# Two modulated layers: gated decay mixing, attention, and mixture-of-experts

A Trainium2 kernel in Tile, and a series of changes to it. Each change is traced through the code, then its result is given.

The kernel streams weights by DMA into a `ring` of SBUF slots, splits most dense weights into F32R high and low halves in `whl` tiles, and forms each product of such split weights with three TensorE matmuls in `mm3`. PSUM is two pools of four banks, `bankA` and `bankB`, and a tile takes its bank at its first write. The start section works in four column groups q: it sums the modulation for the group into `sc` and `sh`, transposes the matching columns of `xt`, writes the modulated activations into `ph` and `pl_`, and accumulates the first three head projections over k into `banks[h]`. There TensorE instructions are pinned to program order and `SEQ` interleaves the modulation of group q with the dense blocks of group q - 1. Later parts compute gates, decay, attention and the expert layers, with semaphores derived from the tile accesses in traced order.

## The inputs

The reference program's inputs, by name, type and shape:

~~~text
x: float32 [1, 256, 1024]
c: float32 [1, 1024]
w_ada: float32 [1024, 14336]
b_ada: float32 [14336]
ln_g: float32 [2, 2, 1024]
ln_b: float32 [2, 2, 1024]
a_w_in: float32 [1, 1024, 4096]
a_conv_w: float32 [1, 4, 2048]
a_conv_b: float32 [1, 2048]
a_wq: float32 [1, 4, 512, 512]
a_wk: float32 [1, 4, 512, 512]
a_wv: float32 [1, 4, 512, 512]
a_w_if: float32 [1, 2048, 8]
a_b_if: float32 [1, 8]
a_gn_g: float32 [1, 2048]
a_skip: float32 [1, 2048]
a_w_out: float32 [1, 2048, 1024]
b_w_kv: float32 [1024, 2048]
b_wq: float32 [1, 1024, 1024]
b_wo: float32 [1, 1024, 1024]
moe_w_router: float32 [1024, 16]
moe_b_router: float32 [16]
moe_w_gate: float32 [2, 16, 1024, 512]
moe_w_up: float32 [2, 16, 1024, 512]
moe_w_down: float32 [2, 16, 512, 1024]
~~~

## The kernel

This version passes the check below. Parts that the changes do not touch are left out, as marked.

~~~python
from collections import deque
from contextlib import ExitStack
from types import SimpleNamespace
import numpy as np
import concourse.bass as bass
import concourse.tile as tile
from concourse import mybir
F32 = mybir.dt.float32
F32R = mybir.dt.float32r
BF16 = mybir.dt.bfloat16
I32 = mybir.dt.int32
AF = mybir.ActivationFunctionType
OP = mybir.AluOpType
AX = mybir.AxisListType
PSUM = bass.MemoryType.PSUM
P = 128
D = 1024
S = 256
NT = S // P
KD = D // P
DI = 2048
KI = DI // P
NH = 4
DH = DI // NH
AH = 16
E = 16
NG = 4
F = 512
SLOTS = 64
ALPHA = (2.0 * 2) ** 0.25
EPS = 1e-5
RING = 10
RING2 = 11
EXTRA = 4
RATE = (0.9, 1.2, 1.0)
ON_PE = (2, 4, 12, 6)
WA = 3
WB = 3
AHEAD = 100
FIRST = 300
POOL_LO = 1000
QZ = 3
LO_TAGS = ("yh", "yl", "aT", "shared")
SMALL = 1
PIN = True
START = dict(p=(1, "P"), P=(0, "P"), v=(1, "V"), V=(0, "V"), g=(1, "G"), G=(0, "G"))
SEQ = "vdd1xPd0", "vdd1xPd0", "vdd1xPd0"
FILL = 8, 2, 8
LEAD = 0, 0
PE_ORDER = 1, 0, 4, 3, 2
LAST = (0, 256), (256, 256), (512, 256), (768, 256)
PAST = 8
AT = 2, 6
BACC = dict(dynamic_dma_scratch_size=1024)
BIG = 1e30
def _columns(groups):
    at, span, o = {}, [], 0
    for g, names in enumerate(groups):
        o0 = o
        for n, w in names:
            at[n] = (g, o - o0, w)
            o += w
        span.append((o0, o - o0))
    return at, span, o
PC, PC_SPAN, NPC = _columns(((("c", KD), ("bada", 112), ("lng", 32), ("lnb", 32), ("wr", KD * E), ("br", E)),
                             (("cb", KI), ("gn", KI), ("skip", KI), ("cw", 4 * KI), ("wif", KI * 8), ("bif", 2))))
CS, CS_SPAN, NCS = _columns(((("ident", P), ("sel4", 1), ("iota", SLOTS), ("selr", E)),
                             (("hide", S), ("before", P), ("self", 12)), (("dist", 384),)))
def constants():
# ... lines 70 to 72 left out
    def put(name, v):
        g, o, w = CS[name]
        o += CS_SPAN[g][0]
        a[:, o:o + w] = v
# ... lines 77 to 82 left out
    put("iota", np.arange(SLOTS)[None, :])
    put("sel4", p % 32 == 0)
    m = np.zeros((P, 12))
    for g in range(4):
# ... lines 87 to 96 left out
class Blocks:
    def __init__(self, parts):
        self.parts = parts
    def __getitem__(self, key):
        p, k, n = key
        size = self.parts[0].shape[1]
        i, j = (k, k + 1) if isinstance(k, int) else (k.start, k.stop)
        assert (j - 1) // size == i // size
        return self.parts[i // size][p, i % size if isinstance(k, int) else slice(i % size, (j - 1) % size + 1), n]
def body(tc, **aps):
    with ExitStack() as ctx:
        _body(ctx, tc, **aps)
def _body(ctx, tc, x, w_ada, a_w_in, a_wq, a_wk, a_wv, a_w_out, b_w_kv, b_wq, b_wo, moe_w_gate, moe_w_up,
          moe_w_down, pc, rows, cst, out):
    nc = tc.nc
    V, A, G = nc.vector, nc.scalar, nc.gpsimd
    pinned = [False]
    def ordered(f):
        def g(*a, **kw):
            ins = f(*a, **kw)
            return tc.keep_in_program_order(ins) if pinned[0] else ins
        return g
    T = SimpleNamespace(matmul=ordered(nc.tensor.matmul), transpose=ordered(nc.tensor.transpose))
    keep = ctx.enter_context(tc.tile_pool(name="keep", bufs=1))
    small = ctx.enter_context(tc.tile_pool(name="small", bufs=2))
    ring = ctx.enter_context(tc.tile_pool(name="ring", bufs=RING * 2))
    psA = ctx.enter_context(tc.tile_pool(name="psA", bufs=4, space=PSUM))
    psB = ctx.enter_context(tc.tile_pool(name="psB", bufs=4, space=PSUM))
    def bankA(name):
        return psA.tile([P, 512], F32, tag="A", name=name)
    def bankB(name):
        return psB.tile([P, 512], F32, tag="B", name=name)
    cs = {0: keep.tile([P, CS_SPAN[0][1]], F32, name="cs")}
    pk = {0: keep.tile([P, PC_SPAN[0][1]], F32, name="pk")}
    xt = keep.tile([P, NT, D], F32, name="xt")
    rw = keep.tile([P, P], F32, name="rw")
    G.memset(rw, 0.0)
    nc.sync.dma_start(pk[0][:, 0:KD], pc[:, 0:KD])
    def load_x(q):
        nc.sync.dma_start(xt[:, :, 256 * q:256 * q + 256], x[:, 256 * q:256 * q + 256].rearrange("(t p) d -> p t d", p=P))
    def C(name):
        g, o, w = CS[name]
        return cs[g][:, o:o + w]
    def K(name):
        g, o, w = PC[name]
        return pk[g][:, o:o + w]
    def load_group(pool, tiles, spans, src, g, queue=A):
        o, w = spans[g]
        tiles[g] = pool.tile([P, w], F32, name=f"group{len(tiles)}_{w}")
        queue.dma_start(tiles[g], src[:, o:o + w])
    ident = C("ident")
    more, plan = deque(), deque()
    work = []
    count = [0]
    def piece(name, src):
        count[0] += 1
        src = src.rearrange("(k p) n -> p k n", p=P)
        _, k, n = src.shape
        m = min(1024 // n, k)
        parts = []
        for i in range(k // m):
            pool = ring
            if plan and plan[0]:
                pool = more[0]
                more.rotate(-1)
            plan.rotate(-1)
            parts.append(pool.tile([P, m, n], F32, tag="w", name=f"{name}_{i}"))
            nc.sync.dma_start(parts[i], src[:, m * i:m * i + m, :])
        return Blocks(parts)
    def more_rings(stack, n, name, lead, side=None):
        new = [stack.enter_context(tc.tile_pool(name=f"{name}{i}", bufs=1, side=side, reuse_waits="tile")) for i in range(n)]
        more.extendleft(new if side is None else new[::-1])
        make_plan(lead)
        def end():
            for p in new:
                more.remove(p)
            make_plan(0)
        stack.callback(end)
    def make_plan(lead):
        plan.clear()
        if more:
            lead = min(lead, len(more) - 1)
            n, m = 2 * RING + len(more) - lead, len(more) - lead
            plan.extend([1] * lead + [(i + 1) * m // n - i * m // n for i in range(n)])
    def room(name, n):
        return [ring.tile([P, 1024], F32, tag="w", name=f"{name}{i}") for i in range(n)]
    def cols(w, j, name):
        v = [piece(f"{name}_{i}", w[512 * i:512 * i + 512, 512 * j:512 * j + 512]) for i in range(2)]
        return lambda k: v[k // 4][:, k % 4:k % 4 + 2, :]
    turn = [0]
    def split(pool, src, name, dst=None):
        if dst is None:
            dst = pool.tile([P, 2, 2, 512], F32R, tag="whl", name=name)
        turn[0] += 1
        with tc.high_priority(AHEAD):
            A.copy(dst[:, 0], src)
            (G if turn[0] % POOL_LO == 0 else V).tensor_tensor(dst[:, 1], src, dst[:, 0].bitcast(F32), op=OP.subtract)
        return [(dst[:, 0, i, :], dst[:, 1, i, :]) for i in range(2)]
    def split_to(hi, lo, src):
        A.copy(hi, src)
        V.tensor_tensor(lo, src, hi.bitcast(F32), op=OP.subtract)
    def mm3(ps, l, r, start, stop):
        T.matmul(ps, l[0], r[0], start=start, stop=False, skip_group_check=True)
        T.matmul(ps, l[0], r[1], start=False, stop=False, skip_group_check=True)
        T.matmul(ps, l[1], r[0], start=False, stop=stop, skip_group_check=True)
    def dense_cm(pool, w, ks, act, banks, name, part=None):
        for i in range(0, len(ks), 2):
            if part is not None and i not in part:
                continue
            pump()
            ws = split(pool, w(ks[i]), f"{name}{ks[i]}")
            for z in range(2):
                if z:
                    pump()
                hi, lo = ws[z]
                h, l = act(i + z)
                for c in range(4):
                    o = banks[c // 2][:, 256 * (c % 2):256 * (c % 2) + 256]
                    mm3(o, (hi[:, P * c:P * c + P], lo[:, P * c:P * c + P]), (h, l), i + z == 0 and c % 2 == 0, i + z == len(ks) - 1)
    def dense_tm(pool, w, ks, act, banks, name):
        for i in range(0, len(ks), 2):
            pump()
            ws = split(pool, w(ks[i]), f"{name}{ks[i]}")
            for z in range(2):
                if z:
                    pump()
                for t in range(NT):
                    mm3(banks[t], act(i + z, t), ws[z], i + z == 0, i + z == len(ks) - 1)
    mod = keep.tile([P, 14, KD], F32, name="mod")
    coef = keep.tile([P, 8, KD], F32, name="coef")
    csil = K("c")
    epsc = keep.tile([P, 1], F32, name="epsc")
    warm = keep.tile([P, 1], F32, name="warm")
    wr = keep.tile([P, KD * E + E], F32, name="wr")
    rb = keep.tile([P, 2 * E], F32, name="rb")
    G.memset(wr, 0.0)
    ones = keep.tile([P, 1], F32, name="ones")
    G.memset(ones, 1.0)
    A.activation(epsc, ones, AF.Silu)
    G.memset(epsc, EPS)
    A.activation(csil, csil, AF.Silu)
    gaterow = {}
    before = keep.tile([P, P], BF16, name="before")
    onesq = keep.tile([P, 1], BF16, name="onesq")
    G.memset(onesq, 1.0)
    def shared(name):
        return keep.tile([P, 512], F32, tag="shared", name=name)
    def is_gate(j):
        return j < 12 and j % 3 == 2
    def ada_load(j, hf, i):
        return piece(f"ada{j}_{hf}_{i}", w_ada[512 * i:512 * i + 512, D * j + 512 * hf:D * j + 512 * hf + 512])
    def ada_sum(j, hf, red, accs):
        ps = bankB(f"adaps{j}_{hf}")
        for z in range(2):
            o = ps[64 * hf + 32 * z:64 * hf + 32 * z + 32, 0:256]
            for q, a in enumerate(accs):
                T.matmul(o, red, a[:, 256 * z:256 * z + 256], start=(q == 0), stop=(q == len(accs) - 1 and not is_gate(j)))
            if is_gate(j):
                for y in range(2):
                    r = 64 + 8 * (j // 3) + 4 * hf + 2 * z + y
                    T.matmul(o[:, P * y:P * y + P], ident[:, r:r + 32], rw, start=False, stop=(y == 1))
        if not is_gate(j):
            mr = small.tile([P, 256], F32, tag="cv", name=f"mr{j}_{hf}")
        elif hf == 0:
            if j % 2 == 0:
                both = shared(f"mr{j}")
                gaterow[j], gaterow[j + 3] = both[:, 0:256], both[:, 256:512]
            mr = gaterow[j]
        else:
            mr = gaterow[j]
        q = slice(64 * hf, 64 * hf + 64)
        A.copy(mr[q, :], ps[q, 0:256])
        return mr
    def ada_columns(j, hf, mr):
        pt = bankB(f"adat{j}_{hf}")
        q = slice(64 * hf, 64 * hf + 64)
        for b in range(2):
            T.transpose(pt[:, 64 * b:64 * b + 64], mr[q, P * b:P * b + P], ident[q, q])
        k = 4 * hf
        V.tensor_tensor(mod[:, j, k:k + 4].rearrange("p (g b) -> p b g", b=2),
                        pt[:, 0:P].rearrange("p (b g z) -> p b g z", b=2, g=2)[:, :, :, 0],
                        K("bada")[:, 8 * j + k:8 * j + k + 4].rearrange("p (g b) -> p b g", b=2), op=OP.add)
    def ada_end(j, hf, red, accs, delay):
        mr = ada_sum(j, hf, red, accs)
        for _ in range(delay):
            yield 0
        if not is_gate(j):
            ada_columns(j, hf, mr)
    def ada_steps(j, hf, nacc=1, delay=8):
        acc = [work[0].tile([P, 512], F32, tag="adacc", name=f"adacc{j}_{hf}_{i}") for i in range(nacc)]
        for i in range(2):
            w = ada_load(j, hf, i)
            for k in range(4):
                n = 4 * i + k
                c = csil[:, n:n + 1]
                a = acc[n % nacc]
                if n < nacc:
# ... lines 294 to 300 left out
    def ada_pe(j, hf, delay=2):
# ... lines 302 to 307 left out
        pr = work[0].tile([P, 512], F32, tag="adacc", name=f"adapr{j}_{hf}")
# ... lines 309 to 313 left out
    def run_all(g):
        for _ in g:
            pass
# ... lines 317 to 319 left out
    def step(g):
        try:
            return next(g)
        except StopIteration:
            return None
    def pump():
        for p in list(tail):
            if step(p[1]) is None:
                tail.remove(p)
        rate[1] = min(rate[1] + rate[0], 4.0)
        while todo and rate[1] >= 1:
            r = step(todo[0][1])
            if r:
                rate[1] -= r
            else:
                tail.append(todo.popleft())
    def ada_all(js=range(14)):
        for q in (tail, todo):
            for p in [p for p in q if p[0] in js]:
                run_all(p[1])
                q.remove(p)
    def queue(js, r):
        rate[0] = r
        todo.extend((j, (ada_pe if j in ON_PE else ada_steps)(j, hf)) for j in js for hf in range(2))
    def gate_rows(j):
        gt = keep.tile([P, D], F32, tag="gate", name=f"gate{j}")
        for h in range(2):
            pg = bankB(f"adag{j}_{h}")
            for g in range(2):
                q = 2 * h + g
                T.matmul(pg[:, 256 * g:256 * g + 256], ident[:, 32 * q:32 * q + 1].to_broadcast([P, P]), gaterow[j],
                         start=True, stop=True)
            A.activation(gt[:, 512 * h:512 * h + 512], pg, AF.Identity, bias=ones)
        return gt
    def coefs(i, ln, jsh, ks=slice(0, KD)):
        sc = coef[:, 2 * i, :]
        sh = coef[:, 2 * i + 1, :]
# ... lines 357 to 364 left out
    def before_moe(layer):
# ... lines 366 to 370 left out
        t = small.tile([P, 2, KD, E], F32, tag="cv", name=f"wrt{layer}")
# ... lines 372 to 380 left out
    def ln_rows(ln, t, scale):
        for q in range(2):
            for h in range(2):
                A.activation(t[q][:, 512 * h:512 * h + 512], ln_bank(ln, q, h, bankB), AF.Copy, scale=scale)
        return t
    def ln_bank(ln, q, h, bank):
        pg = bank(f"lnps{ln}_{q}_{h}")
        for z in range(4):
            r = 32 * q + 8 * ln + 4 * h + z
            T.matmul(pg[:, P * z:P * z + P], ident[:, r:r + 1].to_broadcast([P, P]), rw, start=True, stop=True)
        return pg
    def transposed(src, name, k2):
        pt = bankB(f"{name}{k2}")
        for kk in range(2):
            k = 2 * k2 + kk
            for t in range(NT):
                T.transpose(pt[:, 256 * kk + P * t:256 * kk + P * t + P], src[:, t, P * k:P * k + P], ident)
        return pt
    def modulated(src, emit, name):
        for k2 in range(KD // 2):
            pt = transposed(src, name, k2)
            for kk in range(2):
                emit(2 * k2 + kk, pt[:, 256 * kk:256 * kk + 256], k2 % 2)
    def affine(dst, ps, sc, sh, k, odd):
        if odd:
            V.tensor_scalar(dst, ps, sc[:, k:k + 1], sh[:, k:k + 1], op0=OP.mult, op1=OP.add)
        else:
            A.activation(dst, ps, AF.Identity, bias=sh[:, k:k + 1], scale=sc[:, k:k + 1])
    def affine_split(hi, lo, sc, sh, nm):
        def emit(k, ps, odd):
            t = small.tile([P, S], F32, tag="cv", name=f"{nm}{k}")
            affine(t, ps, sc, sh, k, odd)
            split_to(hi[:, k, :], lo[:, k, :], t)
        return emit
    def preload(func):
        ins = A.activation(warm, epsc, func)
        tc.keep_in_program_order(ins)
        return ins.ins
    def rstd_of(dst, var):
        A.activation(dst, var, AF.Sqrt, bias=epsc)
        V.reciprocal(dst, dst)
    def add_gated(t, o, n, y, gate, name, dst=xt):
        c = slice(o, o + n)
        tmp = small.tile([P, 512], F32, tag="lntmp", name=f"lntmp{name}{t}{o}")[:, 0:n]
        V.tensor_tensor(tmp, y, gate[:, c], op=OP.mult)
        V.tensor_tensor(dst[:, t, c], dst[:, t, c], tmp, op=OP.add)
    def ln_stats(src, t, name):
        st = small.tile([P, 4, 6], F32, tag="lnst", name=f"lnst{name}{t}")
        mv = small.tile([P, 2], F32, tag="lnmv", name=f"lnmv{name}{t}")
        rs = small.tile([P, 1], F32, tag="lnrs", name=f"lnrs{name}{t}")
        for i in range(4):
            V.bn_stats(st[:, i, :], src[:, t, 256 * i:256 * i + 256])
        V.bn_aggr(mv, st)
        rstd_of(rs, mv[:, 1:2])
        return mv[:, 0:1], rs
    def normalise(src, t, st, on_act=False):
        if on_act:
            nb = small.tile([P, 1], F32, tag="lnnb", name=f"lnnb{count[0]}_{t}")
            V.scalar_tensor_tensor(nb, st[0], -1.0, st[1], op0=OP.mult, op1=OP.mult)
            return A.activation(xt[:, t, :], src[:, t, :], AF.Identity, bias=nb, scale=st[1])
        return V.tensor_scalar(xt[:, t, :], src[:, t, :], st[0], st[1], op0=OP.subtract, op1=OP.mult)
    def ln_affine(row):
        for t in range(NT):
            G.tensor_tensor(xt[:, t, :], xt[:, t, :], row[0], op=OP.mult)
            G.tensor_tensor(xt[:, t, :], xt[:, t, :], row[1], op=OP.add)
    actx = ExitStack()
    wsp = actx.enter_context(tc.tile_pool(name="wsp", bufs=WA))
    work.append(actx.enter_context(tc.tile_pool(name="worka", bufs=2)))
    pa = actx.enter_context(tc.tile_pool(name="pa", bufs=1))
    pe = actx.enter_context(tc.tile_pool(name="pe", bufs=1))
    ph = pe.tile([P, KD, S], F32R, tag="hh", name="hh")
    xc, vall = {}, {}
    for n in PE_ORDER:
        if n == 4:
            pl_ = pe.tile([P, KD, S], F32R, name="hl")
        else:
            xc[n] = pe.tile([P, 4, S], F32, tag=f"xc{n}", name=f"xc{n}")
            vall[n] = pe.tile([P, NT, DH], F32, tag=f"v{n}", name=f"v{n}")
    ptx = ExitStack()
    pt1 = ptx.enter_context(tc.tile_pool(name="pt", bufs=1, side="right"))
    sT = pe.tile([P, NH, 384], F32, name="sT")
    wif = pe.tile([P, KI, 32], F32, name="wif")
    G.memset(wif, 0.0)
    win = {}
    banks = [[(bankA, bankB)[h // 2](f"xm{h}_{i}") for i in range(2)] for h in range(3)]
    hact = lambda k: (ph[:, k, :], pl_[:, k, :])
    def xm_dense(h, w, banks, part):
        dense_cm(wsp, w, range(KD), hact, banks, f"win{h}_", part)
    sc, sh = coef[:, 0, :], mod[:, 0, :]
    def stay_warm(n, name):
        ps = bankB(f"warm{name}")
        for _ in range(n):
            tc.keep_in_program_order(T.matmul(ps, onesq.to_broadcast([P, P]), onesq.to_broadcast([P, 512]), start=True, stop=True))
    stay_warm(FILL[0], 0)
    def start_ada_load(q):
        for m in (1, 0):
            wada[m, q] = piece(f"ada{m}_{q}", w_ada[:, D * m + 256 * q:D * m + 256 * q + 256])
            if m and q == 0:
                nc.sync.dma_start(cs[0][:, 0:P + 1], cst[:, 0:P + 1])
                load_x(0)
                nc.sync.dma_start(pk[0][:, KD:], pc[:, KD:PC_SPAN[0][1]])
            elif m:
                load_x(q)
    def start_sum(q, m, eng):
        w = wada[m, q]
        if eng == "P":
            ps = bankB(f"adas{m}_{q}")
            acc = [work[0].tile([P, 256], F32, tag="adacc", name=f"adacs{m}_{q}")]
            for k in range(KD):
                g = 32 * (k % 4)
                T.matmul(ps[g:g + 32, 0:256], csil[:, k:k + 1].to_broadcast([P, 32]), w[:, k, :],
                         start=(k < 4), stop=(k >= 4), skip_group_check=True)
                if q == 0 and k % 4 == 3:
                    stay_warm(FILL[1], f"{m}{k}")
            with tc.high_priority(FIRST):
                A.copy(acc[0], ps[:, 0:256])
        else:
            e = V if eng == "V" else G
            two = work[0].tile([P, 2, 256], F32, tag="adacc", name=f"adacs{m}_{q}")
            acc = [two[:, 0], two[:, 1]]
            with tc.high_priority(FIRST):
                for k in range(KD):
                    a, c = acc[k % 2], csil[:, k:k + 1]
                    if k < 2:
                        e.tensor_scalar(a, w[:, k, :], c, 0.0, op0=OP.mult, op1=OP.add)
                    else:
                        e.scalar_tensor_tensor(a, w[:, k, :], c, a, op0=OP.mult, op1=OP.add)
        sums[m, q] = acc, C("sel4") if eng == "P" else ones
    def start_mod(q, m):
        acc, red = sums[m, q]
        pt = bankB(f"adat{m}_{q}")
        with tc.high_priority(FIRST):
            for b in range(2):
                for i, a in enumerate(acc):
                    T.matmul(pt[:, b:b + 1], a[:, P * b:P * b + P], red, start=(i == 0), stop=(i == len(acc) - 1))
            k = slice(2 * q, 2 * q + 2)
            if m:
                V.scalar_tensor_tensor(sc[:, k], pt[:, 0:2], 1.0, K("bada")[:, KD + 2 * q:KD + 2 * q + 2], op0=OP.add, op1=OP.add)
            else:
                V.tensor_tensor(sh[:, k], pt[:, 0:2], K("bada")[:, k], op=OP.add)
    def start_emit(q, tx):
        emit = affine_split(ph, pl_, sc, sh, "aff0_")
        if q == 0:
            stay_warm(FILL[2], "x")
        with tc.high_priority(FIRST):
            for kk in range(2):
                emit(2 * q + kk, tx[:, 256 * kk:256 * kk + 256], kk)
    def start_loads(q):
        for h in range(3):
            win[h, 2 * q] = piece(f"win{h}_{q}", a_w_in[256 * q:256 * q + 256, 512 * h:512 * h + 512])[:, 0:2, :]
        if q == 1:
            load_group(pa, pk, PC_SPAN, pc, 1, nc.sync)
            G.tensor_copy(wif[:, :, 0:8], K("wif").rearrange("p (k j) -> p k j", j=8))
            nc.sync.dma_start(cs[0][:, P + 1:], cst[:, P + 1:CS_SPAN[0][1]])
            load_group(pa, cs, CS_SPAN, cst, 1, nc.sync)
            nc.sync.dma_start(rw[0:96, :], rows)
            G.tensor_copy(before, C("before"))
    def start_dense(q, hs=range(3)):
        for h in hs:
            xm_dense(h, lambda k: win[h, k], banks[h], range(2 * q, 2 * q + 2))
            yield
    wada, sums = {}, {}
    start_ada_load(0)
    start_loads(0)
    pinned[0] = PIN
    for m in (1, 0):
        start_sum(0, m, "P")
        start_mod(0, m)
    start_emit(0, transposed(xt, "tx", 0))
    for q in range(1, 4):
        start_ada_load(q)
        start_loads(q)
        dense = start_dense(q - 1)
        for i, op in enumerate(SEQ[q - 1]):
            if op == "d":
                next(dense)
            elif op == "x":
                tx = transposed(xt, "tx", q)
            elif op in "01":
                start_mod(q, int(op))
                if op == "0":
                    start_emit(q, tx)
            else:
                m, eng = START[op]
                start_sum(q, m, eng)
        for _ in dense:
            pass
    pinned[0] = False
    for t in range(NT):
        G.tensor_scalar(xt[:, t, :], xt[:, t, :], ALPHA, 0.0, op0=OP.mult, op1=OP.add)
    def xm_part(h, banks=None):
        if banks is None:
            banks = [bankA(f"xm{h}_{i}") for i in range(2)]
            xm_dense(h, cols(a_w_in, h, f"win{h}"), banks, None)
        xm = pt1.tile([P, 4, 3 + S], F32, tag="xm", name=f"xm{h}")
        G.memset(xm[:, :, 0:3], 0.0)
        for i in range(2):
            A.copy(xm[:, 2 * i:2 * i + 2, 3:3 + S], banks[i].rearrange("p (a b) -> p a b", a=2))
        mh = pt1.tile([P, 4, S], F32R, tag="mh", name=f"mh{h}")
        ml = pt1.tile([P, 4, S], F32R, tag="ml", name=f"ml{h}")
        split_to(mh, ml, xm[:, :, 3:3 + S])
        cw = K("cw").rearrange("p (j k) -> p j k", j=4)
        cv = pa.tile([P, 4, S], F32, tag="q", name=f"cv{h}")
        for j in range(4):
            for c in range(4):
                n = 4 * h + c
                if j == 0:
                    A.activation(cv[:, c, :], xm[:, c, 0:S], AF.Identity, bias=K("cb")[:, n:n + 1], scale=cw[:, 0, n:n + 1])
                else:
                    V.scalar_tensor_tensor(cv[:, c, :], xm[:, c, j:j + S], cw[:, j, n:n + 1], cv[:, c, :], op0=OP.mult, op1=OP.add)
        A.activation(xc[h], cv, AF.Silu)
        ch = pa.tile([P, 4, S], F32R, tag="ch", name=f"ch{h}")
        cl = pt1.tile([P, 4, S], F32R, tag="cl", name=f"cl{h}")
        split_to(ch, cl, xc[h])
        return mh, ml, ch, cl
    def qkv_part(h, parts):
        mh, ml, ch, cl = parts
        wv, wq, wk = [(lambda v: lambda k: v[:, k:k + 2, :])(piece(f"w{n}{h}", w[h])) for n, w in (("v", a_wv), ("q", a_wq), ("k", a_wk))]
        banks = [bankA(f"v{h}_{t}") for t in range(NT)]
        dense_tm(wsp, wv, range(4), lambda k, t: (mh[:, k, P * t:P * t + P], ml[:, k, P * t:P * t + P]), banks, f"wv{h}_")
        for t in range(NT):
            A.copy(vall[h][:, t, :], banks[t])
        qT = pa.tile([P, 4, S], F32, tag="q", name=f"qT{h}")
        kT = pa.tile([P, 4, S], F32, tag="k", name=f"kT{h}")
        for nm, w, dst in (("q", wq, qT), ("k", wk, kT)):
            banks = [bankA(f"{nm}{h}_{i}") for i in range(2)]
            dense_cm(wsp, w, range(4), lambda k: (ch[:, k, :], cl[:, k, :]), banks, f"w{nm}{h}_")
            for i in range(2):
                pv = banks[i].rearrange("p (a b) -> p a b", a=2)
                A.copy(dst[:, 2 * i:2 * i + 2, :], pv)
        ps = bankB(f"sps{h}")
        for k in range(4):
# ... lines 613 to 616 left out
    def gates_part():
# ... lines 618 to 621 left out
        sif = pa.tile([P, S], F32, name="sif")
        V.tensor_copy(sif, pif[:, 0:S])
        pg2 = bankB("pgates")
        T.matmul(pg2[0:NH, 0:S], C("self")[:, 0:4], sif, start=True, stop=True)
        T.matmul(pg2[0:NH, S:2 * S], C("self")[:, 4:8], sif, start=True, stop=True)
        r1 = [small.tile([NH, 2, S], F32, tag="lntmp", name=f"grow{i}") for i in range(2)]
        gi, gf, ge, gu = [r1[i // 2][:, i % 2, :] for i in range(4)]
        gl, gd = [small.tile([NH, S], F32, tag="cv", name=f"growa{i}") for i in range(2)]
# ... lines 630 to 646 left out
        gM = pa.tile([P, S], F32, name="gM")
# ... lines 648 to 655 left out
        gcol = pa.tile([P, NT, 8], F32, name="gcol")
        V.tensor_copy(gcol, pcol[:, 0:16].rearrange("p (t j) -> p t j", t=2))
        return gM, gcol
    def decay_part(h, gM, gcol):
        hide = C("hide")
        pm = bankB(f"pm{h}")
        T.matmul(pm[:, 0:S], ident[:, h:h + 1].to_broadcast([P, P]), gM, start=True, stop=True)
        arg = small.tile([P, 384], F32, tag="lntmp", name=f"arg{h}")
        V.scalar_tensor_tensor(arg[:, 0:S], pm[:, 0:S], gcol[:, 0, h:h + 1], hide, op0=OP.subtract, op1=OP.max)
        V.scalar_tensor_tensor(arg[:, S:384], pm[:, P:S], gcol[:, 1, h:h + 1], hide[:, 0:P], op0=OP.subtract, op1=OP.max)
        A.activation(arg, arg, AF.Exp, scale=-1.0)
        V.tensor_tensor(sT[:, h, :], sT[:, h, :], arg, op=OP.mult)
    for _ in start_dense(3, range(1)):
        pass
    parts = xm_part(0, banks[0])
    for _ in start_dense(3, range(1, 3)):
        pass
    queue((2, 3, 4, 5, 12, 13, 6, 7), RATE[0])
    for h in range(1, NH):
        nxt = xm_part(h, banks[h] if h < 3 else None)
        qkv_part(h - 1, parts)
        parts = nxt
# ... lines 678 to 681 left out
    zs = {}
    def z_dense(h, part):
        if h not in zs:
            zs[h] = cols(a_w_in, 4 + h, f"wz{h}"), [(bankA if h < 2 else bankB)(f"z{h}_{i}") for i in range(2)]
        dense_cm(wsp, zs[h][0], range(KD), hact, zs[h][1], f"wz{h}_", part)
    def z_out(h):
        sz = pa.tile([P, 4, S], F32, tag=("q", "k")[h % 2], name=f"sz{h}")
        for i in range(2):
            A.activation(sz[:, 2 * i:2 * i + 2, :], zs[h][1][i].rearrange("p (a b) -> p a b", a=2), AF.Silu)
        return sz
    def z_part(h):
        z_dense(h, range(KD))
        return z_out(h)
# ... lines 695 to 699 left out
    for h in range(NH):
        T.matmul(pd[32 * h:32 * h + 32, 0:S], ones.to_broadcast([P, 32]), sT[:, h, 0:S], start=True, stop=False)
        T.matmul(pd[32 * h:32 * h + 32, P:S], ones.to_broadcast([P, 32]), sT[:, h, S:384], start=False, stop=True)
    dr = small.tile([P, S], F32, tag="cv", name="denrow")
    A.copy(dr, pd[:, 0:S])
    pdt = bankB("pdt")
    for t in range(NT):
        T.transpose(pdt[:, P * t:P * t + P], dr[:, P * t:P * t + P], ident)
    den = pa.tile([P, NT, NH], F32, name="den")
# ... lines 709 to 712 left out
    den2 = pa.tile([P, NT, NH], F32, name="den2")
    V.tensor_tensor(den2, den, den, op=OP.mult)
    def num_part(h):
        nums = []
        for t in range(NT):
            pn = bankB(f"num{h}_{t}")
            src = [(0, sT[:, h, P * t:P * t + P])] + ([(1, sT[:, h, S:384])] if t else [])
            for i, (s_, l) in enumerate(src):
                T.matmul(pn, l, vall[h][:, s_, :], start=(i == 0), stop=(i == len(src) - 1))
            nums.append(pn)
        mv = small.tile([P, NT, 2], F32, tag="gnmv", name=f"gnmv{h}")
        for t in range(NT):
            st = small.tile([P, 6], F32, tag="gnst", name=f"gnst{h}_{t}")
            V.bn_stats(st, nums[t])
            V.bn_aggr(mv[:, t, :], st)
        sg = small.tile([P, NT], F32, tag="sg", name=f"sg{h}")
# ... lines 729 to 731 left out
        hn = pa.tile([P, NT, DH], F32, tag="ch", name=f"hn{h}")
        nb = small.tile([P, NT], F32, tag="gnnb", name=f"gnnb{h}")
# ... lines 734 to 737 left out
    def act_part(h, hn):
        hl = []
        def room_for():
            for n in ("v", "xc"):
                hl.append(pe.tile([P, 4, S], F32R, tag=f"{n}{h % 2}", name=f"a{n}{h}"))
        def split_half(c2):
            c = slice(2 * c2, 2 * c2 + 2)
            split_to(hl[0][:, c, :], hl[1][:, c, :], sz[h][:, c, :])
        if h >= 2:
            room_for()
        for c2 in range(2):
# ... lines 749 to 753 left out
            for c in range(2):
                n = 4 * h + 2 * c2 + c
                u = small.tile([P, S], F32, tag="cv", name=f"u{n}")
# ... lines 757 to 767 left out
    def wout_load(h):
        return [piece(f"wout{h}_{hf}", a_w_out[512 * h:512 * h + 512, 512 * hf:512 * hf + 512]) for hf in range(2)]
    def wout_part(h, w, ahl):
        ws = {}
        late = pe.tile([P, 2, 2, 512], F32R, tag="hh", name="wlate") if h == 3 else None
# ... lines 773 to 802 left out
    def moe(layer, y, gate1, last):
        ln0 = 2 * layer
        jm = 6 * layer + 3
        with ExitStack() as mc:
            pm = mc.enter_context(tc.tile_pool(name=f"pm{layer}", bufs=1, reuse_waits="tile"))
            p2 = mc.enter_context(tc.tile_pool(name=f"pmd{layer}", bufs=2, reuse_waits="tile"))
# ... lines 809 to 811 left out
            xT = pm.tile([P, NT, KD, P], F32, tag="xe", name=f"xT{layer}")
            xh = pm.tile([P, NT, D], F32R, tag="acc", name=f"xh{layer}")
            xl = {(t, h): (keep if n == "shared" else pm).tile([P, 512], F32R, tag=n, name=f"xl{layer}_{t}{h}")
                  for (t, h), n in zip(((0, 0), (0, 1), (1, 0), (1, 1)), LO_TAGS)}
            lg = pm.tile([P, NT, E], F32, name=f"lg{layer}")
            for t in range(NT):
# ... lines 818 to 828 left out
                lr = small.tile([P, P], F32, tag="cv", name=f"lr{layer}_{t}")
# ... lines 830 to 836 left out
            def split_x(t):
                with tc.issue_after(end):
                    A.copy(xh[:, t, :], xt[:, t, :])
                for h in range(2):
                    c = slice(512 * h, 512 * h + 512)
                    G.tensor_tensor(xl[t, h], xt[:, t, c], xh[:, t, c].bitcast(F32), op=OP.subtract)
            split_x(0)
            def sm(nm, shape, dt=F32):
                return pm.tile([P] + shape, dt, name=f"{nm}_{layer}")
            def bc(t, n):
                return t.unsqueeze(len(t.shape)).to_broadcast(list(t.shape) + [n])
# ... lines 848 to 860 left out
            def losses(dst, s):
                for d, ge, lt in ((1, 0, 1), (2, 2, 2), (3, 1, 0)):
                    V.tensor_tensor(dst[:, :, d:4, ge], s[:, :, 0:4 - d], s[:, :, d:4], op=OP.is_ge)
                    V.tensor_tensor(dst[:, :, 0:4 - d, lt], s[:, :, 0:4 - d], s[:, :, d:4], op=OP.is_lt)
# ... lines 865 to 891 left out
            W = sm("W", [NT, E])
# ... lines 893 to 898 left out
            def onehot(q):
                oh = ohs[q] = pm.tile([P, NT, 4, SLOTS], F32R, tag="oh", name=f"onehot{layer}_{q}")
                for t in range(NT):
                    V.tensor_tensor(oh[:, t], bc(pos[:, t, 4 * q:4 * q + 4], SLOTS),
                                    C("iota").unsqueeze(1).to_broadcast([P, 4, SLOTS]), op=OP.is_equal)
# ... lines 904 to 912 left out
            def slots(t, e, n):
                return ohs[e // 4][:, t, e % 4:e % 4 + n, :].rearrange("p e s -> p (e s)")
            def gather(q):
                xe = pm.tile([P, KD, 256], F32, tag="xe", name=f"xe{layer}_{q}")
                for k2 in range(KD // 2):
                    if q:
                        hi = pm.tile([P, NT, S], F32R, tag=("yh", "aT")[k2 % 2], name=f"ghi{layer}_{q}{k2}")
                        lo = (small if k2 % 2 else pm).tile([P, NT, S], F32R, tag=("yl", "lntmp")[k2 % 2], name=f"glo{layer}_{q}{k2}")
# ... lines 921 to 938 left out
            def slots_T(b):
# ... lines 940 to 944 left out
                ohT[b] = p2.tile([P, S], F32R, tag="ohT", name=f"ohT{layer}_{b}")
# ... lines 946 to 948 left out
            def chunks(b):
                return ((0, 512), (512, 512)) if b < E // 2 - SMALL else LAST
# ... lines 951 to 956 left out
            ws = {}
            def load(b, part, ahead=0):
                n = max(i for i, (c, p, _) in enumerate(order) if (c, p) == (b, part)) + 1 + ahead
                for c, p, i in order[len(ws):n]:
# ... lines 961 to 967 left out
            def gate_up(b, xe, p, name, between=None, bank=bankA):
                ps = bank(f"{name}{layer}_{b}")
                for k in range(KD):
                    if between and k == KD // 2:
                        between()
                    for z in range(2):
                        T.matmul(ps[64 * z:64 * z + 64, :], xe[:, k, P * (b % 2) + 64 * z:P * (b % 2) + 64 * z + 64],
                                 ws[b, p, 2 * (k // 4) + z][:, k % 4, :], start=(k == 0), stop=(k == KD - 1))
                return ps
            def gated(b, pg):
                a = shared(f"a{layer}_{b}")
                A.activation(a, pg, AF.Silu)
                return a
            def up_part(b, xe, a):
                pu = gate_up(b, xe, 1, "pu")
                V.tensor_tensor(a, a, pu, op=OP.mult)
            def transposed_a(b, a, tag="aT"):
                pt = bankB(f"aT{layer}_{b}")
                for k in range(4):
                    T.transpose(pt[:, P * k:P * k + P], a[:, P * k:P * k + P], ident)
                aT = pm.tile([P, 4, P], F32, tag=tag, name=f"aT{layer}_{b}")
                A.copy(aT, pt.rearrange("p (k s) -> p k s", k=4))
                return aT
            def down(b, h, py, aT):
                for k in range(4):
                    for z in range(2):
                        T.matmul(py[64 * z:64 * z + 64, :], aT[:, k, 64 * z:64 * z + 64], ws[b, 2, 2 * h + z][:, k, :],
                                 start=(k == 0), stop=(k == 3))
# ... lines 996 to 1007 left out
            def outputs(b, h, py):
                o, w = chunks(b)[h]
                if b == last_b:
                    if not yg:
                        yg.append(pm.tile([P, D], F32, tag="xe", name=f"yg{layer}"))
# ... lines 1013 to 1015 left out
                yh, yl = [pm.tile([P, w], F32R, tag=n, name=f"{n}{layer}_{b}_{h}") for n in ("yh", "yl")]
# ... lines 1017 to 1030 left out
            def overflow():
                with tc.tile_pool(name=f"ov{layer}", bufs=1) as po_:
# ... lines 1033 to 1036 left out
                    def next_w():
                        turn[0] += 1
                        return wts[turn[0] % 4]
# ... lines 1040 to 1046 left out
                    cnt = po_.tile([P, 1], F32, name=f"ocnt{layer}")
                    V.memset(cnt, 0.0)
                    with tc.For_i(0, E, 1) as e:
                        sel = po_.tile([P, E], F32, name=f"osel{layer}")
                        wc = po_.tile([P, NT], F32, name=f"owc{layer}")
                        V.tensor_scalar(sel, C("iota")[:, 0:E], cnt, None, op0=OP.is_equal)
                        V.tensor_scalar(cnt, cnt, 1.0, None, op0=OP.add)
                        for t in range(NT):
                            s2 = po_.tile([P, E], F32, name=f"os2{layer}_{t}")
                            V.tensor_tensor(s2, W2[:, t, :], sel, op=OP.mult)
                            V.tensor_reduce(wc[:, t:t + 1], s2, axis=AX.X, op=OP.add)
                        for t in range(NT):
# ... lines 1059 to 1073 left out
                            for h in range(2):
# ... lines 1075 to 1081 left out
                                tmp = small.tile([P, 512], F32, tag="lntmp", name=f"oy{layer}_{t}{h}")
# ... lines 1083 to 1088 left out
            acc = pm.tile([P, NT, D], F32, tag="acc", name=f"acc{layer}")
# ... lines 1090 to 1095 left out
            def rest():
                n = nc.values_load(mxi[0:1, 0:1], min_val=0, max_val=S)
                with tc.If(n > SLOTS):
                    overflow()
# ... lines 1100 to 1137 left out
    wsp = bctx.enter_context(tc.tile_pool(name="wspb", bufs=WB, reuse_waits="tile"))
    pbh = bctx.enter_context(tc.tile_pool(name="pbh", bufs=1, reuse_waits="tile"))
    pb3 = bctx.enter_context(tc.tile_pool(name="pb3", bufs=3, reuse_waits="tile"))
    work[0] = bctx.enter_context(tc.tile_pool(name="workb", bufs=2, reuse_waits="tile"))
    pb = bctx.enter_context(tc.tile_pool(name="pb", bufs=1, reuse_waits="tile"))
    qh = pb.tile([P, KD, S], F32R, name="qh")
    ql = pb.tile([P, KD, S], F32R, name="ql")
    kh = pb.tile([P, KD, S], F32R, name="kh")
    kl = pb.tile([P, KD, S], F32R, name="kl")
# ... lines 1147 to 1149 left out
    kT = pbh.tile([P, KD, S], F32, tag="kT", name="bkT")
    vv = pbh.tile([P, NT, D], F32, tag="vv", name="bv")
    qzs = [pb.tile([P, 2, 2, S], F32, name=f"qz{i}") for i in range(QZ)]
# ... lines 1153 to 1157 left out
    def k_part(i):
        w = cols(b_w_kv, i, f"wk_{i}")
        banks = [bankA(f"bk{i}_{c}") for c in range(2)]
        dense_cm(wsp, w, range(KD), lambda k: (kh[:, k, :], kl[:, k, :]), banks, f"bk{i}_")
        for c in range(2):
            A.copy(kT[:, 4 * i + 2 * c:4 * i + 2 * c + 2, :], banks[c].rearrange("p (a b) -> p a b", a=2))
    def v_part(i):
        w = cols(b_w_kv, 2 + i, f"wv_{i}")
        banks = [bankA(f"bv{i}_{t}") for t in range(NT)]
        dense_tm(wsp, w, range(KD), lambda k, t: (kh[:, k, P * t:P * t + P], kl[:, k, P * t:P * t + P]), banks, f"bv{i}_")
        for t in range(NT):
            A.copy(vv[:, t, 512 * i:512 * i + 512], banks[t])
    def q_part(i):
        w = cols(b_wq, i, f"wq_{i}")
        banks = [bankA(f"bq{i}_{c}") for c in range(2)]
        dense_cm(wsp, w, range(KD), lambda k: (qh[:, k, :], ql[:, k, :]), banks, f"bq{i}_")
        for c2 in range(2):
            pv = banks[c2].rearrange("p (a b) -> p a b", a=2)
            qz = qzs[(2 * i + c2) % QZ]
            V.tensor_scalar(qz[0:64, 0], pv[0:64], 0.125, None, op0=OP.mult)
            V.tensor_scalar(qz[64:128, 1], pv[64:128], 0.125, None, op0=OP.mult)
    def scores(e):
        qz = qzs[(e // 2) % QZ]
        sb = pb3.tile([P, 2, 384], F32, tag="sb", name=f"sb{e}")
# ... lines 1182 to 1187 left out
        mx = small.tile([P, NT, 2], F32, tag="mx", name=f"mx{e}")
        sm_ = small.tile([P, NT, 2], F32, tag="smx", name=f"smx{e}")
# ... lines 1190 to 1198 left out
    def attend(e, sb):
        po = bankA(f"bo{e}")
        for par in range(2):
# ... lines 1202 to 1205 left out
            pT = work[0].tile([P, 384], F32, tag="pT", name=f"bpT{h}")
# ... lines 1207 to 1215 left out
    lnrow = pbh.tile([P, 2, D], F32, tag="oh", name="lnrow")
    ln_affine(ln_rows(1, [lnrow[:, q, :] for q in range(2)], ALPHA))
    oh_ = pbh.tile([P, KD, S], F32R, tag="oh", name="oh_")
    ol_ = pbh.tile([P, KD, S], F32R, name="ol_")
# ... lines 1220 to 1243 left out
    def wo_mm(t, hf, k, wp):
        mm3(yB[t][hf], (oh_[:, k, P * t:P * t + P], ol_[:, k, P * t:P * t + P]), wp, k == 0, k == KD - 1)
# ... lines 1246 to 1253 left out
    late = [pbh.tile([P, 2, 2, 512], F32R, tag=n, name=f"{n}_wo") for n in ("kT", "vv")]
# ... lines 1255 to 1267 left out
_BIG = ['x', 'w_ada', 'a_w_in', 'a_wq', 'a_wk', 'a_wv', 'a_w_out', 'b_w_kv', 'b_wq', 'b_wo', 'moe_w_gate', 'moe_w_up',
        'moe_w_down']
_OUT = (S, D)
# ... lines 1271 to 1287 left out
def kernel(**inputs):
# ... lines 1289 to 1293 left out
    for n, a in arr.items():
        feeds[f"in_{n}_dram"] = a
        args[n] = nc.dram_tensor(f"in_{n}_dram", a.shape, mybir.dt.from_np(a.dtype), kind="ExternalInput").ap()
    args["out"] = nc.dram_tensor("out_0_dram", _OUT, F32, kind="ExternalOutput").ap()
# ... lines 1298 to 1302 left out
~~~

## The check

Each version is built for the chip and then run in the instruction-level simulator with its race detector on. The run must end, and the outputs must be finite and agree with the reference within bounds. A version can fail by a data race (a PSUM bank conflict among them), a semaphore race, a deadlock, NaN or inf, wrong values, a read of memory that it has not written, or a refusal by the build. The simulator fills memory that was never written with NaN and refuses most reads of bytes that still belong to an earlier tile. Tile gives a tile its slot at its first write; tiles of one tag take their slots in the order in which the code first writes them, while other ready work may be reordered; a deadlock over slots is found when the kernel is built.

## Change 1, to the kernel above

~~~diff
--- before.py
+++ after.py
@@ -44,7 +44,7 @@
 SMALL = 1
 PIN = True
 START = dict(p=(1, "P"), P=(0, "P"), v=(1, "V"), V=(0, "V"), g=(1, "G"), G=(0, "G"))
-SEQ = "vdd1xPd0", "vdd1xPd0", "vdd1xPd0"
+SEQ = "vddd1xdPd0", "vddd1xdPd0", "vddd1xdPd0"
 FILL = 8, 2, 8
 LEAD = 0, 0
 PE_ORDER = 1, 0, 4, 3, 2
@@ -199,6 +199,10 @@
         T.matmul(ps, l[0], r[0], start=start, stop=False, skip_group_check=True)
         T.matmul(ps, l[0], r[1], start=False, stop=False, skip_group_check=True)
         T.matmul(ps, l[1], r[0], start=False, stop=stop, skip_group_check=True)
+    def block_cm(banks, w, act, start, stop):
+        for c in range(4):
+            o = banks[c // 2][:, 256 * (c % 2):256 * (c % 2) + 256]
+            mm3(o, tuple(v[:, P * c:P * c + P] for v in w), act, start and c % 2 == 0, stop)
     def dense_cm(pool, w, ks, act, banks, name, part=None):
         for i in range(0, len(ks), 2):
             if part is not None and i not in part:
@@ -208,11 +212,7 @@
             for z in range(2):
                 if z:
                     pump()
-                hi, lo = ws[z]
-                h, l = act(i + z)
-                for c in range(4):
-                    o = banks[c // 2][:, 256 * (c % 2):256 * (c % 2) + 256]
-                    mm3(o, (hi[:, P * c:P * c + P], lo[:, P * c:P * c + P]), (h, l), i + z == 0 and c % 2 == 0, i + z == len(ks) - 1)
+                block_cm(banks, ws[z], act(i + z), i + z == 0, i + z == len(ks) - 1)
     def dense_tm(pool, w, ks, act, banks, name):
         for i in range(0, len(ks), 2):
             pump()
@@ -464,8 +464,6 @@
     win = {}
     banks = [[(bankA, bankB)[h // 2](f"xm{h}_{i}") for i in range(2)] for h in range(3)]
     hact = lambda k: (ph[:, k, :], pl_[:, k, :])
-    def xm_dense(h, w, banks, part):
-        dense_cm(wsp, w, range(KD), hact, banks, f"win{h}_", part)
     sc, sh = coef[:, 0, :], mod[:, 0, :]
     def stay_warm(n, name):
         ps = bankB(f"warm{name}")
@@ -537,8 +535,11 @@
             G.tensor_copy(before, C("before"))
     def start_dense(q, hs=range(3)):
         for h in hs:
-            xm_dense(h, lambda k: win[h, k], banks[h], range(2 * q, 2 * q + 2))
-            yield
+            ws = split(wsp, win[h, 2 * q], f"win{h}_{2 * q}")
+            for z in range(2):
+                k = 2 * q + z
+                block_cm(banks[h], ws[z], hact(k), k == 0, k == KD - 1)
+                yield
     wada, sums = {}, {}
     start_ada_load(0)
     start_loads(0)
@@ -571,7 +572,7 @@
     def xm_part(h, banks=None):
         if banks is None:
             banks = [bankA(f"xm{h}_{i}") for i in range(2)]
-            xm_dense(h, cols(a_w_in, h, f"win{h}"), banks, None)
+            dense_cm(wsp, cols(a_w_in, h, f"win{h}"), range(KD), hact, banks, f"win{h}_")
         xm = pt1.tile([P, 4, 3 + S], F32, tag="xm", name=f"xm{h}")
         G.memset(xm[:, :, 0:3], 0.0)
         for i in range(2):
~~~

The change makes `start_dense` split its weights itself and yield after each k block, through a new `block_cm` that `dense_cm` also uses, and lengthens each `SEQ` string to match. Two things are to be checked: whether the new pinned order still lets every `bankB` and `whl` tile get its slot, and whether each bank of `banks[h]` is started only at k 0 and stopped only at `KD - 1`.

`start_dense` now yields 3 × 2 = 6 times and each `SEQ` string holds five `d`, so `for _ in dense:` runs the sixth block. In trip 1 the pinned first writes in `bankB` are `adat1_1`, `tx1`, `adas0_1`, `xm2_0`, `xm2_1`, `adat0_1`. `xm2_1` is the fifth and takes the slot of `adat1_1`, whose VectorE reader needs only its own matmuls. `adat0_1` takes that of `adas0_1`, freed by `A.copy(acc[0], ps[:, 0:256])`. Later trips keep the `xm2` pair and rotate the other two slots in the same way. `whl` has `WA = 3` slots, and the fourth split waits for the blocks of the first, which stand earlier in the pinned order. No wait points forward.

`k = 2 * q + z` covers 0 to 7 once over q 0 to 3, because every generator is drained. `start and c % 2 == 0` is true only at k 0 for c 0 and 2, the first half of each bank; c 1 and 3 then overwrite cleared bits. `k == KD - 1` stops every half at k 7.

Verdict: it passes the check.

Result: the version passed the check.

## Change 2, to the kernel above

~~~diff
--- before.py
+++ after.py
@@ -665,11 +665,9 @@
         V.scalar_tensor_tensor(arg[:, S:384], pm[:, P:S], gcol[:, 1, h:h + 1], hide[:, 0:P], op0=OP.subtract, op1=OP.max)
         A.activation(arg, arg, AF.Exp, scale=-1.0)
         V.tensor_tensor(sT[:, h, :], sT[:, h, :], arg, op=OP.mult)
-    for _ in start_dense(3, range(1)):
-        pass
+    start_dense(3, range(1))
     parts = xm_part(0, banks[0])
-    for _ in start_dense(3, range(1, 3)):
-        pass
+    start_dense(3, range(1, 3))
     queue((2, 3, 4, 5, 12, 13, 6, 7), RATE[0])
     for h in range(1, NH):
         nxt = xm_part(h, banks[h] if h < 3 else None)
~~~

The change replaces the two `for` loops over `start_dense(3, ...)` with bare calls of it. Two things are to be checked: whether the matmuls of k 6 and 7 are issued into `banks[h]` before `xm_part` copies those banks, and whether the `win[h, 6]` pieces are still consumed so that their `ring` slots pass on in order.

`start_dense` contains `yield`, so calling it returns a generator and runs no line of its body until something iterates it. The trips q = 1 to 3 build `start_dense(q - 1)` and drain it, which issues k 0 to 5 into `banks[0]` to `banks[2]`. The only calls with q = 3 are the two bare ones, whose objects are dropped. No matmul for k 6 or 7 is issued into those banks, and `xm_part(0, banks[0])` copies sums over six of the eight k blocks; heads 1 and 2 follow through `banks[h] if h < 3 else None`. Of these four projections only that of head 3 runs the whole `range(KD)`.

`start_loads(3)` still loads `win[0, 6]`, `win[1, 6]` and `win[2, 6]` into three `ring` slots that now have no reader. A tile's release waits for its accessors, here the DMA alone, so the slots pass on and nothing blocks.

The banks hold finite, written partial sums, so the kernel ends, but three of four heads lack a quarter of their contraction and the output is wrong.

Verdict: it gives wrong values.

Result: the version gave wrong values.

~~~text
output 0 (1, 256, 1024): relative error 6.585e-01 (under 2e-2 is asked for); farthest at (0, 0, 1018): -2.4531991481781006 for 1.4941813945770264
~~~

## Change 3, to the kernel above

~~~diff
--- before.py
+++ after.py
@@ -518,7 +518,8 @@
                 V.scalar_tensor_tensor(sc[:, k], pt[:, 0:2], 1.0, K("bada")[:, KD + 2 * q:KD + 2 * q + 2], op0=OP.add, op1=OP.add)
             else:
                 V.tensor_tensor(sh[:, k], pt[:, 0:2], K("bada")[:, k], op=OP.add)
-    def start_emit(q, tx):
+    def start_emit(q):
+        tx = transposed(xt, "tx", q)
         emit = affine_split(ph, pl_, sc, sh, "aff0_")
         if q == 0:
             stay_warm(FILL[2], "x")
@@ -546,7 +547,7 @@
     for m in (1, 0):
         start_sum(0, m, "P")
         start_mod(0, m)
-    start_emit(0, transposed(xt, "tx", 0))
+    start_emit(0)
     for q in range(1, 4):
         start_ada_load(q)
         start_loads(q)
@@ -555,11 +556,9 @@
             if op == "d":
                 next(dense)
             elif op == "x":
-                tx = transposed(xt, "tx", q)
+                start_emit(q)
             elif op in "01":
                 start_mod(q, int(op))
-                if op == "0":
-                    start_emit(q, tx)
             else:
                 m, eng = START[op]
                 start_sum(q, m, eng)
~~~

The change moves the `transposed` call into `start_emit` and calls `start_emit(q)` at the `x` step instead of after `start_mod(q, 0)`. Two things are to be checked: whether the `tx` bank and the other `bankB` tiles still get slots in the pinned order, and whether the columns of `sc` and `sh` that `affine` reads for this q are written before `start_emit` reads them.

In trip 1 the pinned first writes in `bankB` are `adat1_1`, `tx1`, `adas0_1`, `xm2_0`, `xm2_1`, `adat0_1`. `tx1` now has its readers traced directly after its transposes, before `adas0_1`, and `adas0_1` is freed by its `A.copy`. At `adat0_1` only the two `xm2` banks must stay, so on slot counts alone the four suffice.

`SEQ[0]` is `"vdd1xPd0"`. Step `1` writes `sc[:, 2:4]`; step `x` now calls `start_emit(1)`; step `0`, three steps later, is the first line that writes `sh[:, 2:4]`. `sh` is `mod[:, 0, :]`, and `mod` is a `keep` tile without a memset, in which `start_mod(0, 0)` has filled only columns 0 and 1 of that row.

`emit(2, ...)` reaches `A.activation(dst, ps, AF.Identity, bias=sh[:, k:k + 1], scale=sc[:, k:k + 1])` with k = 2, and `emit(3, ...)` reads column 3. The write of step `0` is traced later, so it is held behind these reads instead of feeding them. The shift is read from bytes of `mod` that nothing has written.

Verdict: it reads memory that it has not written, or goes out of bounds.

Result: the version read memory that it had not written, or went out of bounds.

~~~text
RuntimeError: Attempt to read data for sbuf tensor mod_76 (id: 10) accessed memory that's uninitialized
~~~
